# A change to a kernel

A Trainium2 kernel in Tile. Each change is traced through the code before it is run; then its result is given, and at the end why.

## The inputs

From the reference program:

~~~python
D_MODEL = 1024
BATCH = 1
SEQ = 256
DEPTH = 2
GRID_W = 64
CTX_LEN = 256
N_MIXERS = 2
HEAD_DIM = 64
N_HEADS = D_MODEL // HEAD_DIM
DECAY_LORA = 64
AAA_LORA = 64
GATE_LORA = 128
CONV_W = 3
N_EXPERTS = 16
N_GROUPS = 4
EXPERTS_PER_GROUP = N_EXPERTS // N_GROUPS
TOP_K = 2
EXPERT_DIM = 512
N_RWKV = (DEPTH + N_MIXERS - 1) // N_MIXERS
N_SCONV = DEPTH // N_MIXERS
RMS_EPS = 1e-6
GN_EPS = 64e-5
L2_EPS = 1e-12
kernel_name = 'hybrid_rwkv7_shortconv_grouped_moe_prefix_dit'
_drawn_inputs = setup_inputs
def setup_inputs(seed: int = 0) -> dict:
    key = jax.random.key(seed)
    ks = iter(jax.random.split(key, 48))
    def nrm(shape, scale):
        return scale * jax.random.normal(next(ks), shape, jnp.float32)
    def uni(shape, lo, hi):
        return jax.random.uniform(next(ks), shape, jnp.float32, lo, hi)
    d, na, nb = D_MODEL, N_RWKV, N_SCONV
    inv = d ** -0.5
    return {
        'x': nrm((BATCH, SEQ, d), 1.0),
        'c': nrm((BATCH, d), 1.0),
        'ctx': nrm((BATCH, CTX_LEN, d), 1.0),
        'c_ctx': nrm((d,), 1.0),
        'ada_w': nrm((DEPTH, d, 6 * d), 0.5 * inv),
        'ada_b': nrm((DEPTH, 6 * d), 0.01),
        'norm_g': 1.0 + nrm((DEPTH, 2, d), 0.02),
        'rw_mu': uni((na, 6, d), 0.0, 1.0),
        'rw_w_rkv': nrm((na, 3, d, d), inv),
        'rw_w0': uni((na, 2, d), -6.0, -1.0),
        'rw_w1': nrm((na, 2, d, DECAY_LORA), inv),
        'rw_w2': nrm((na, 2, DECAY_LORA, d), 0.1 * DECAY_LORA ** -0.5),
        'rw_a0': nrm((na, 2, d), 0.1),
        'rw_a1': nrm((na, 2, d, AAA_LORA), inv),
        'rw_a2': nrm((na, 2, AAA_LORA, d), 0.5 * AAA_LORA ** -0.5),
        'rw_g1': nrm((na, d, GATE_LORA), inv),
        'rw_g2': nrm((na, GATE_LORA, d), GATE_LORA ** -0.5),
        'rw_k_k': 0.85 + nrm((na, d), 0.05),
        'rw_k_a': 1.0 + nrm((na, d), 0.05),
        'rw_r_k': nrm((na, N_HEADS, HEAD_DIM), 0.1),
        'rw_gn_w': 1.0 + nrm((na, d), 0.02),
        'rw_gn_b': nrm((na, d), 0.01),
        'rw_w_o': nrm((na, d, d), inv),
        'sc_w_in': nrm((nb, d, 3 * d), inv),
        'sc_conv': nrm((nb, CONV_W, d), CONV_W ** -0.5),
        'sc_w_out': nrm((nb, d, d), inv),
        'router_w': nrm((d, N_EXPERTS), inv),
        'router_b': nrm((N_EXPERTS,), 0.01),
        'moe_w_gate': nrm((DEPTH, N_EXPERTS, d, EXPERT_DIM), inv),
        'moe_w_up': nrm((DEPTH, N_EXPERTS, d, EXPERT_DIM), inv),
        'moe_w_down': nrm((DEPTH, N_EXPERTS, EXPERT_DIM, d), EXPERT_DIM ** -0.5),
        'final_g': 1.0 + nrm((d,), 0.02),
    }
def setup_inputs(seed=0):
    import zlib
    import numpy as np
    out = dict(_drawn_inputs(seed))
    spreads = {}
    factors = {'rw_w1': 8.0,
     'rw_w2': 4.591,
     'rw_r_k': 3.033,
     'rw_gn_w': 11.347,
     'rw_gn_b': 40.907,
     'final_g': 23.84}
    for name, (base, spread) in spreads.items():
        noise = np.random.default_rng([zlib.crc32(name.encode()), seed]).standard_normal(out[name].shape)
        drawn = base * np.exp(spread * noise) if base else spread * noise
        out[name] = __import__('jax').numpy.asarray(drawn.astype(out[name].dtype))
    for name, factor in factors.items():
        out[name] = (out[name] * factor).astype(out[name].dtype)
    return out
~~~

## The kernel

This version passes the check below. Parts that the changes do not touch are left out, as marked.

~~~python
# ... lines 1 to 3 stand in the diff
import concourse.tile as tile
from concourse import mybir
F32 = mybir.dt.float32
F32R = mybir.dt.float32r
AF = mybir.ActivationFunctionType
ALU = mybir.AluOpType
AX = mybir.AxisListType
PSUM = bass.MemoryType.PSUM
DRAM = bass.MemoryType.DRAM
D = 1024
T = 256
TC = 256
TT = T + TC
P = 128
NB = D // P
CH = 64
NCH = TT // CH
E = 16
FE = 512
# ... lines 23 to 28 stand in the diff
       ("rb", 16)]
VO = {}
NV = 0
# ... lines 32 to 40 stand in the diff
    CO[_n] = NC
    NC += _w
def _constants():
    c = np.zeros((P, NC), np.float32)
    p = np.arange(P)
    r = p % 64
    def put(name, a):
        a = np.broadcast_to(np.asarray(a, np.float32).reshape(a.shape[0], -1), (P, dict(_CN)[name]))
        c[:, CO[name]:CO[name] + a.shape[1]] = a
    s = np.arange(64)
    one = np.ones((P, 64))
# ... lines 52 to 59 stand in the diff
                           np.concatenate([one, r[:, None] >= s[None]], 1)], 1))
    put("hsel", np.stack([p < 64, p >= 64], 1))
    put("sel", np.stack([p % 32 == 0, p % 32 == 1], 1))
    put("one2", np.ones((P, 2)))
    put("ones", np.ones((P, P)))
    put("tri", p[:, None] < p[None])
    put("iota", np.broadcast_to(p[None], (P, P)))
    put("gidx", np.broadcast_to(4.0 - np.tile(np.arange(4), 2)[None], (P, 8)))
    put("eidx", np.broadcast_to(16.0 - np.tile(np.arange(16), 2)[None], (P, 32)))
    return c
class Kern:
    def __init__(self, tc, nc, io):
        self.tc, self.nc, self.io = tc, nc, io
    def split(self, hi, lo, src):
        self.nc.scalar.copy(hi, src)
        self.nc.vector.tensor_sub(lo, src, hi.bitcast(F32))
    def mm3(self, out, lhs, rhs, start, stop):
        mm = self.nc.tensor.matmul
        mm(out, lhs[0], rhs[0], start=start, stop=False)
        mm(out, lhs[0], rhs[1], start=False, stop=False)
        mm(out, lhs[1], rhs[0], start=False, stop=stop)
    def v(self, name, i=0, n=1):
        return self.vec[:, VO[name] + i:VO[name] + i + n]
    def k(self, name, a=0, b=None):
        w = dict(_CN)[name]
        t, o = (self.cst, 0) if CO[name] < NC1 else (self.cst2, NC1)
        return t[:, CO[name] - o + a:CO[name] - o + (w if b is None else b)]
# ... lines 87 to 89 left out
        ring = self.ring if self.nw % (nb + ne) < nb else self.extra
# ... lines 91 to 99 left out
    def ada(self, l, cg):
# ... lines 101 to 113 left out
        nc.vector.tensor_add(self.mod[l][:, cg * 4:cg * 4 + 4, :],
                             p2[:, 0:8].rearrange("p (q n) -> p q n", n=2),
                             self.v("ada_b", l * 48 + cg * 4, 4).unsqueeze(2).broadcast_to([P, 4, 2]))
    def rms_scale(self, dst, src, n, pool, psum):
# ... lines 118 to 120 left out
        for fb in range(NB):
# ... lines 122 to 133 left out
        for t in range(nt):
            nc.tensor.transpose(pb[:, t * P:t * P + P], rs[:, 2 * t:2 * t + 1].broadcast_to([P, P]), self.k("ident"))
        for fb in range(NB):
# ... lines 137 to 143 left out
    def setup(self, es):
# ... lines 145 to 147 left out
        self.ring = es.enter_context(tc.tile_pool(name="ring", bufs=2))
# ... lines 149 to 152 left out
        self.cst = keep.tile([P, NC1], F32, name="cst")
        nc.scalar.dma_start(self.cst, io["cst"][:, :NC1])
# ... lines 155 to 163 left out
    def rwkv_proj(self):
        tc, nc, io = self.tc, self.nc, self.io
        with ExitStack() as es:
# ... lines 167 to 169 left out
            tmp = es.enter_context(tc.tile_pool(name="p1tmp", bufs=2))
# ... lines 171 to 174 left out
            x = xsp.tile([P, NB, TT], F32, tag="xs", name="x")
# ... lines 176 to 178 left out
            xn = big.tile([P, NB, TT], F32, name="xn")
            xx = big.tile([P, NB, TT], F32, name="xx")
            self.rms_scale(x, x, TT, tmp, ps)
            al, bl = self.mod_cols(0, 0, 0, 0, "l0")
            ac, bc = self.mod_cols(0, 0, 0, 1, "c0")
            for fb in range(NB):
# ... lines 185 to 188 left out
                for lo, hi, w in ((0, TC, TC), (TC, TT, 64)):
# ... lines 190 to 196 left out
            def mixed(which, n):
                lo = TT - n
                hi_t = xsp.tile([P, NB, n], F32R, tag="xs", name=f"xh{which}")
                lo_t = xsp.tile([P, NB, n], F32R, tag="xs", name=f"xl{which}")
                for fb in range(NB):
                    t = tmp.tile([P, TT], F32, tag="mix", name="mix")[:, :n]
# ... lines 203 to 213 left out
            def defer(*gens):
                for g in list(pend):
                    if next(g, 0) == 0:
                        pend.remove(g)
                for g in gens:
                    if next(g, 0) != 0:
                        pend.append(g)
            def proj_fm(which, wi, n, done):
                xh, xl = mixed(which, n)
                for half in range(2):
                    for q in range(2):
                        wh, wl = wsplit(self.wpiece(io["rk"][wi, half][:, 2048 * q:2048 * q + 2048]))
                        wh = wh.rearrange("p (f k m) -> p f k m", f=2, k=NB)
                        wl = wl.rearrange("p (f k m) -> p f k m", f=2, k=NB)
                        for f in range(2):
                            fb = half * 4 + q * 2 + f
# ... lines 230 to 234 left out
            def k_done(fb, pt):
                kt = tmp.tile([P, TT], F32, tag="ko", name="ko", bufs=3)
                nc.vector.tensor_copy(kt, pt)
                nc.scalar.dma_start(self.k_d[fb], kt)
                sq = tmp.tile([P, TT], F32, tag="mix", name="ksq")
                nc.scalar.activation(sq, pt, AF.Square, scale=self.v("k_k", fb))
                yield 1
# ... lines 242 to 250 left out
                nc.scalar.copy(rx, rn.unsqueeze(2).broadcast_to([P, 8, 64]))
                yield 1
                rb = ps2.tile([P, 512], F32, tag="n", name="rnps")
                for t in range(4):
                    nc.tensor.transpose(rb[:, t * P:t * P + P],
                                        rx[:, 2 * t:2 * t + 2, :].rearrange("p a b -> p (a b)"), self.k("ident"))
                kk = tmp.tile([P, TT], F32, tag="kko", name="kko")
                nc.vector.scalar_tensor_tensor(kk, kt, self.v("k_k", fb), rb, op0=ALU.mult, op1=ALU.mult)
                nc.scalar.dma_start(self.kk_d[fb], kk)
            def r_done(fb, pt):
                rt = tmp.tile([P, TT], F32, tag="ro", name="ro")[:, :T]
                nc.vector.tensor_copy(rt, pt)
                nc.scalar.dma_start(self.r_d[fb], rt)
                yield 1
            proj_fm(1, 1, TT, k_done)
            w1 = tmp.tile([P, NB, 3, P], F32, tag="lora1", name="lora1", bufs=1)
            nc.scalar.dma_start(w1, io["lora1"])
            for which, j in ((3, 0), (4, 1), (5, 2)):
                n = TT if j < 2 else T
# ... lines 270 to 281 left out
            proj_fm(0, 0, T, r_done)
            xh, xl = mixed(2, TT)
            for half in range(2):
                for q in range(2):
                    wh, wl = wsplit(self.wpiece(io["wv"][half][:, 2048 * q:2048 * q + 2048]))
                    wh = wh.rearrange("p (k m) -> p k m", k=NB)
                    wl = wl.rearrange("p (k m) -> p k m", k=NB)
                    for tt in range(4):
# ... lines 290 to 294 left out
                        vt = tmp.tile([P, 256], F32, tag="vo", name="vo")
                        nc.vector.tensor_copy(vt, pt)
                        o = half * 512 + q * 256
                        nc.scalar.dma_start(self.v_d[tt * P:tt * P + P, o:o + 256], vt)
    def rwkv_wkv(self, todo):
        tc, nc, io = self.tc, self.nc, self.io
        with ExitStack() as es:
            st = es.enter_context(tc.tile_pool(name="p2st", bufs=1))
            two = es.enter_context(tc.tile_pool(name="p2two", bufs=2))
            four = es.enter_context(tc.tile_pool(name="p2four", bufs=4))
            el = es.enter_context(tc.tile_pool(name="p2el", bufs=1))
            self.ps_ada = pp = es.enter_context(tc.tile_pool(name="p2pp", bufs=2, space=PSUM))
            pq_ = es.enter_context(tc.tile_pool(name="p2pq", bufs=4, space=PSUM))
# ... lines 308 to 313 left out
            al_bd = static([P, NCH, P], "al_bd")
            be_bd = static([P, NCH, P], "be_bd")
            ka_bd = static([P, NCH, P], "ka_bd")
            d_bd = static([P, NCH, P], "d_bd")
            ao_bd = static([P, NCH, P], "ao_bd")
            b_bd = [static([P, NCH, P], f"b_bd{i}") for i in range(4)]
            v_bd = [static([P, NCH, P], f"v_bd{i}") for i in range(2)]
            at_bd = [static([P, NCH, P], f"at_bd{i}", None) for i in range(4)]
            s_bd = [[static([P, P], f"s_bd{d}{i}") for i in range(2)] for d in range(2)]
            peb = [static([P, NCH, 65], f"peb{d}", 1.0) for d in range(2)]
            a_d = static([P, 32, 32], "a_d")
            a_l = static([P, 32, 32], "a_l", None)
            t_l = static([P, 16, 32], "t_l", None)
            t_d = static([P, 32, 16], "t_d", None)
            rst = static([P, NCH, 64], "rst", 1.0)
            nc.gpsimd.memset(rst[:, :, 0:1], 0.0)
            kah = st.tile([P, NB], F32, name="kah")
            kai = st.tile([P, NB], F32, name="kai")
            nc.vector.tensor_scalar_mul(kah, self.v("k_a", 0, 8), 0.5)
            nc.vector.tensor_scalar(kai, kah, -1.0, 1.0, op0=ALU.mult, op1=ALU.add)
            wah = st.tile([P, 32], F32, name="wah")
            nc.vector.tensor_scalar_mul(wah, self.v("w0", 0, 32), 0.5)
            def halves(fn):
                for h in range(2):
                    fn(h, slice(64 * h, 64 * h + 64))
            def c64(t):
                return t.rearrange("p (c t) -> p c t", t=64)
            def pcopy(out, in_):
                nc.gpsimd.tensor_scalar_mul(out, in_, 1.0)
            class Pair:
                pass
            def load(fb):
                q = Pair()
                q.fb = fb
                q.fs = fs = slice(fb * P, fb * P + P)
                q.kt = two.tile([P, TT], F32, tag="kt", name="kt", bufs=1)
# ... lines 350 to 375 stand in the diff
                nc.tensor.matmul(wp, q.l2[:, d, :], self.tw, start=True, stop=True)
                ap_ = pp.tile([P, 512], F32, tag="ada", name="ap_")
                nc.tensor.matmul(ap_, q.l2[:, 2 + d, :], self.ta, start=True, stop=True)
                yield
                ws = el.tile([P, TT], F32, tag="ws", name="ws")
                nc.scalar.activation(ws, wp, AF.Tanh, bias=wah[:, 8 * d + fb:8 * d + fb + 1], scale=0.5)
                at = el.tile([P, TT], F32, tag="at", name="at")
                nc.scalar.activation(at, ap_, AF.Tanh, bias=wah[:, 16 + 8 * d + fb:16 + 8 * d + fb + 1], scale=0.5)
                nc.vector.tensor_scalar_add(ws, ws, 1.0)
                ls = el.tile([P, NCH, 64], F32, tag="ls", name="ls")
                nc.vector.tensor_tensor_scan(out=ls.rearrange("p c t -> p (c t)")[:, ::o],
                                             data0=rst.rearrange("p c t -> p (c t)"), data1=ws[:, ::o],
                                             initial=0.0, op0=ALU.mult, op1=ALU.add)
                pe = peb[d]
                incl = pe[:, :, 0:64] if d else pe[:, :, 1:65]
                excl = pe[:, :, 1:65] if d else pe[:, :, 0:64]
                tot = pe[:, :, 0:1] if d else pe[:, :, 64:65]
                nc.scalar.activation(incl, ls, AF.Exp, scale=-0.5 * CDEC)
                ex = ls
                nc.scalar.activation(ex, ls, AF.Exp, scale=0.5 * CDEC)
                kd = el.tile([P, TT], F32, tag="kd", name="kd")
                nc.vector.tensor_scalar(kd, at, kah[:, fb:fb + 1], kai[:, fb:fb + 1], op0=ALU.mult, op1=ALU.add)
                nc.vector.tensor_mul(kd, kd, q.kt)
                if d == 0:
                    pcopy(q.kdsum, kd[:, TC:])
                else:
                    nc.gpsimd.tensor_add(q.kdsum, q.kdsum, kd[:, TC:])
                    nc.vector.scalar_tensor_tensor(q.kdsum, q.kdsum, self.v("r_k", fb), q.rt,
                                                   op0=ALU.mult, op1=ALU.mult)
                yield
                halves(lambda h, hs: nc.gpsimd.tensor_mul(al_bd[hs, :, 64 * h:64 * h + 64][:, :, ::o],
                                                          c64(q.kk)[hs], excl[hs]))
                q.bk = bk = el.tile([P, NCH, 2, 64], F32, tag="bk", name="bk")
                nc.vector.scalar_tensor_tensor(at, at, 1.0, q.kk, op0=ALU.add, op1=ALU.mult)
                nc.vector.scalar_tensor_tensor(bk[:, :, 0, ::o], c64(at), 0.5, ex, op0=ALU.mult, op1=ALU.mult)
# ... lines 411 to 418 stand in the diff
                nc.vector.tensor_mul(rdl[:, :, 64:], c64(q.rt), incl[:, 4:8])
                q.rd[d] = [rdc, rdl]
                yield
# ... lines 422 to 429 stand in the diff
                    cs = slice(4 * g, 4 * g + 4)
                    pab = pq_.tile([P, 4, P], F32, tag="q", name="pab")
                    for j in range(4):
                        nc.tensor.matmul(pab[:, j], al_bd[:, 4 * g + j],
                                         q.bk[:, 4 * g + j].rearrange("p a t -> p (a t)"), start=True, stop=True)
                    nc.scalar.copy(q.apl[:, d, cs, :], pab[:, :, 0:64])
                    halves(lambda h, hs: nc.vector.tensor_mul(q.b[d][hs, cs, hs], pab[hs, :, 64:], mb[hs]))
                    yield
                    pat = pq_.tile([P, 4, P], F32, tag="q", name="pat")
                    for j in range(4):
                        nc.tensor.transpose(pat[:, j], al_bd[:, 4 * g + j], self.k("ident"))
                    nc.scalar.copy(q.at[d][:, cs], pat)
                    yield
                    for dst, stat, mk in ((q.gq[d][g], be_bd, "maskg"), (q.hk[d][g], ka_bd, "maskh")):
                        pq = pq_.tile([P, 4, P], F32, tag="q", name="pq")[:, :, :w]
                        for j in range(4):
                            nc.tensor.matmul(pq[:, j], stat[:, 4 * g + j], q.rd[d][g][:, j], start=True, stop=True)
                        mq = self.k(mk, P * d, P * d + w).unsqueeze(1).broadcast_to([P, 4, w])
                        if g == 0:
                            nc.scalar.copy(dst, pq)
                        else:
                            nc.vector.tensor_mul(dst, pq, mq)
                        yield
            def inverse(q):
                for b in range(4):
                    qs = slice(32 * b, 32 * b + 32)
                    cs = slice(32 * (b % 2), 32 * (b % 2) + 32)
# ... lines 457 to 463 stand in the diff
                    m, n = kk // 2 + 1, 31 - kk
                    u = el.tile([P, 144], F32, tag="lv", name="lv")
                    u = u[:, :m * n].rearrange("p (c i) -> p c i", i=n)
                    nc.vector.tensor_mul(u, a_l[:, kk:kk + 1, kk + 1:].broadcast_to([P, m, n]),
                                         t_l[:, 0:m, kk:kk + 1].broadcast_to([P, m, n]))
                    nc.vector.tensor_sub(t_l[:, 0:m, kk + 1:], t_l[:, 0:m, kk + 1:], u)
                    yield
                nc.vector.transpose(out=t_d.rearrange("p u j -> p j u"), in_=t_l)
                yield
            def solve(q, d):
                for b in range(4):
                    qs = slice(32 * b, 32 * b + 32)
                    nc.scalar.copy(d_bd[qs, :, qs].rearrange("p c (m a) -> p c m a", a=2),
                                   t_d.rearrange("p (a u) m -> p u m a", a=2)[qs, 8 * d:8 * d + 8])
                for h in range(2):
                    hs = slice(64 * h + 32, 64 * h + 64)
                    nc.vector.tensor_copy(ao_bd[hs, :, 64 * h:64 * h + 32], q.apl[hs, d, :, 0:32])
                def product(g, stat, rhs):
                    w = 64 if g == 0 else P
                    pq = pq_.tile([P, 4, P], F32, tag="q", name="pq")[:, :, :w]
                    for j in range(4):
                        nc.tensor.matmul(pq[:, j], stat[:, 4 * g + j], rhs[:, j], start=True, stop=True)
                    return pq
                y0, u = [None] * 2, [None] * 2
                for g in range(2):
                    w = 64 if g == 0 else P
                    y0[g] = el.tile([P, 4, w], F32, tag=f"y0{g}", name="y0")
                    nc.scalar.copy(y0[g], product(g, d_bd, q.gq[d][g]))
                    yield
                for g in range(2):
                    w = 64 if g == 0 else P
                    u[g] = el.tile([P, 4, w], F32, tag=f"u{g}", name="u")
                    nc.scalar.copy(u[g], product(g, ao_bd, y0[g]))
                    yield
                for g in range(2):
                    nc.vector.tensor_sub(y0[g], y0[g], product(g, d_bd, u[g]))
                    yield
                for g in range(2):
                    nc.vector.tensor_sub(q.rd[d][g], q.rd[d][g], product(g, q.at[d], y0[g]))
                    yield
                    nc.vector.tensor_sub(q.hk[d][g], q.hk[d][g], product(g, q.b[d], y0[g]))
                    yield
            def chain(q):
                q.yt = yt = two.tile([P, 2, P], F32, tag="yt", name="yt")
                po = [[None] * NCH for _ in range(2)]
                def where(i, d):
                    return i // 4, (3 - i % 4 if d else i % 4)
                def hpart(i, d):
                    g, j = where(i, d)
                    m = 64 if g == 0 else P
                    po[d][i] = pc.tile([P, 512], F32, tag="pc", name="po")[:m, :P]
                    nc.tensor.matmul(po[d][i], q.hk[d][g][:, j], q.vbd[:, 4 * g + j], start=True, stop=i == 0)
                for i in range(NCH):
                    for d in range(2):
                        g, j = where(i, d)
                        hpart(i, d)
                        p = po[d][i]
                        if i > 0:
                            nc.tensor.matmul(p, q.rd[d][g][:, j], s_bd[d][i % 2], start=False, stop=True)
                        if i < NCH - 1:
                            sn = s_bd[d][(i + 1) % 2]
                            nc.vector.tensor_copy(sn[0:64, 0:64], p[0:64, 0:64])
                            nc.scalar.copy(sn[64:, 64:], p[0:64, 64:])
                        if g == 1:
                            y = yt[64 * (j % 2):64 * (j % 2) + 64, j // 2, :]
                            if i < 6:
                                nc.scalar.copy(y, p[64:, :])
                            else:
                                nc.vector.tensor_add(y, y, p[64:, :])
                        yield
            def finish(q):
                fb = q.fb
                pbn = pp.tile([P, 512], F32, tag="ada", name="pbn")
                for a in range(2):
                    nc.tensor.matmul(pbn[:, 2 * a:2 * a + 2], q.kdsum[:, a * P:a * P + P], self.k("hsel"),
                                     start=True, stop=True)
                bn = el.tile([P, 4], F32, tag="bn", name="bn")
                nc.vector.tensor_copy(bn, pbn[:, 0:4])
                y4 = q.yt.rearrange("p a (h v) -> p (a h) v", h=2)
                bv = el.tile([P, 4, 64], F32, tag="bv", name="bv")
                nc.gpsimd.tensor_mul(bv, q.vt.rearrange("p a (h v) -> p (a h) v", h=2),
                                     bn.unsqueeze(2).broadcast_to([P, 4, 64]))
                yield
                nc.vector.tensor_add(y4, y4, bv)
                mean = el.tile([P, 4], F32, tag="mean", name="mean")
                nc.vector.tensor_reduce(mean, y4, axis=AX.X, op=ALU.add)
                nc.vector.tensor_scalar_mul(mean, mean, 1.0 / 64)
                nc.vector.tensor_sub(y4, y4, mean.unsqueeze(2).broadcast_to([P, 4, 64]))
                nc.vector.tensor_mul(bv, y4, y4)
                nc.vector.tensor_reduce(mean, bv, axis=AX.X, op=ALU.add)
                nc.scalar.activation(mean, mean, AF.Sqrt, bias=self.eps_gn, scale=1.0 / 64)
                nc.vector.reciprocal(mean, mean)
                nc.vector.tensor_mul(y4, y4, mean.unsqueeze(2).broadcast_to([P, 4, 64]))
                yield
                pyt = pp.tile([P, 512], F32, tag="ada", name="pyt")
                for a in range(2):
                    nc.tensor.transpose(pyt[:, a * P:a * P + P], q.yt[:, a, :], self.k("ident"))
                pg = pp.tile([P, 512], F32, tag="ada", name="pg")
                nc.tensor.matmul(pg[:, :T], q.g2, self.sg, start=True, stop=True)
                yg = self.yg[:, fb, :]
                nc.vector.tensor_scalar(yg, pyt[:, :T], self.v("gn_w", fb), self.v("gn_b", fb),
                                        op0=ALU.mult, op1=ALU.add)
                nc.vector.tensor_mul(yg, yg, pg[:, :T])
                yield
            def adas(n):
                for _ in range(n):
                    if todo:
                        self.ada(*todo.pop(0))
                        yield
            def seq(*gens):
                for g in gens:
                    yield from g
            def late(n, gen):
                for _ in range(n):
                    yield
                yield from gen
            def drive(*gw):
                gens = [[g, w, 0.0] for g, w in gw if g is not None]
                while gens:
                    x = min(gens, key=lambda x: x[2])
                    try:
                        next(x[0])
                        x[2] += 1.0 / x[1]
                    except StopIteration:
                        gens.remove(x)
            def front(q):
# ... lines 590 to 615 stand in the diff
            assert not todo
    def dense(self, tiles, act, pool, psum, done, base=0):
        for half, src in enumerate(tiles):
            for q in range(2):
                w = self.wpiece(src[:, 2048 * q:2048 * q + 2048])
                h = pool.tile([P, 2, NB, P], F32R, tag="wh", name="wh")
                l = pool.tile([P, 2, NB, P], F32R, tag="wl", name="wl")
                self.split(h, l, w.rearrange("p (f k m) -> p f k m", f=2, k=NB))
                for f in range(2):
                    fo = half * 4 + q * 2 + f
                    pt = psum.tile([P, 512], F32, tag="proj", name="dps")[:, :T]
                    for kc in range(NB):
                        self.mm3(pt, (h[:, f, kc], l[:, f, kc]), (act[0][:, kc], act[1][:, kc]),
                                 kc == 0, kc == NB - 1)
                    done(fo, pt)
    def residual(self, l, which, fb, h, pt):
        self.nc.vector.scalar_tensor_tensor(h[:, fb, :], pt, self.mod[l][:, which * 8 + fb, 0:1], h[:, fb, :],
                                            op0=ALU.mult, op1=ALU.add)
    def run(self, stop=None):
        tc, nc, io = self.tc, self.nc, self.io
        with ExitStack() as es:
            self.setup(es)
            dr = es.enter_context(tc.tile_pool(name="dr", bufs=1, space=DRAM))
            self.k_d = dr.tile([NB, P, TT], F32, name="k_d")
            self.kk_d = dr.tile([NB, P, TT], F32, name="kk_d")
            self.r_d = dr.tile([NB, P, T], F32, name="r_d")
            self.v_d = dr.tile([TT, D], F32, name="v_d")
            h = self.keep.tile([P, NB, T], F32, name="h")
            with ExitStack() as e2:
                mid = e2.enter_context(tc.tile_pool(name="mid", bufs=1))
                self.tw = mid.tile([P, TT], F32, name="tw")
                self.ta = mid.tile([P, TT], F32, name="ta")
                self.sg = mid.tile([P, T], F32, name="sg")
# ... lines 649 to 652 left out
                with ExitStack() as e3:
# ... lines 654 to 656 left out
                    yh = pool.tile([P, NB, T], F32R, name="yh", bufs=1)
                    yl = pool.tile([P, NB, T], F32R, name="yl", bufs=1)
# ... lines 659 to 666 left out
            self.cst2 = self.keep.tile([P, NC - NC1], F32, name="cst2")
            nc.scalar.dma_start(self.cst2, io["cst"][:, NC1:])
# ... lines 669 to 679 left out
            with ExitStack() as e4:
                pool = e4.enter_context(tc.tile_pool(name="fin", bufs=2))
                psum = e4.enter_context(tc.tile_pool(name="finps", bufs=2, space=PSUM))
                hn = pool.tile([P, NB, T], F32, name="hn", bufs=1)
                self.rms_scale(hn, h, T, pool, psum)
# ... lines 685 to 687 left out
    def conv(self, h):
        tc, nc, io = self.tc, self.nc, self.io
        with ExitStack() as es:
# ... lines 691 to 694 left out
            xn = one.tile([P, NB, T], F32, name="xn1")
            xh = one.tile([P, NB, T], F32R, name="xh1")
            xl = one.tile([P, NB, T], F32R, name="xl1")
            u = one.tile([P, NB, T], F32, name="u1")
            oh = one.tile([P, NB, T], F32R, name="oh1")
            ol = one.tile([P, NB, T], F32R, name="ol1")
            self.rms_scale(xn, h, T, pool, psum)
# ... lines 702 to 710 left out
            def b_done(fo, pt):
                c = pool.tile([P, T], F32, tag="mix", name="cvo")
# ... lines 713 to 727 left out
    def route(self, h2, pool, psum):
# ... lines 729 to 739 left out
        nc.vector.tensor_add(sel.rearrange("p (t e) -> p t e", t=2), s.rearrange("p (t e) -> p t e", t=2),
                             self.v("rb", 0, 16).unsqueeze(1).broadcast_to([P, 2, 16]))
# ... lines 742 to 749 left out
        def first_max(oh, val, n, idx, tag):
# ... lines 751 to 754 left out
            nc.vector.tensor_tensor(out=o3, in0=v3, in1=m.unsqueeze(2).broadcast_to([P, 2, n]), op=ALU.is_equal)
            nc.vector.tensor_mul(oh, oh, idx)
            nc.vector.tensor_reduce(m, o3, axis=AX.X, op=ALU.max)
            nc.vector.tensor_tensor(out=o3, in0=idx.rearrange("p (t n) -> p t n", n=n),
                                    in1=m.unsqueeze(2).broadcast_to([P, 2, n]), op=ALU.is_equal)
        gh = tl(8, "r_gh")
        first_max(gh, gs, 4, self.k("gidx"), "g")
        ghb = gh.unsqueeze(2).broadcast_to([P, 8, 4])
# ... lines 763 to 766 left out
        nc.vector.tensor_add(selm.rearrange("p (g e) -> p g e", e=4), selm.rearrange("p (g e) -> p g e", e=4),
                             low[:, 0:8].unsqueeze(2).broadcast_to([P, 8, 4]))
# ... lines 769 to 781 left out
        nc.vector.tensor_mul(c3, c3, den.unsqueeze(2).broadcast_to([P, 2, 16]))
# ... lines 783 to 796 left out
    def moe(self, l, h):
        tc, nc, io = self.tc, self.nc, self.io
        with ExitStack() as es:
# ... lines 800 to 804 left out
            with ExitStack() as e2:
                pre = e2.enter_context(tc.tile_pool(name="mop", bufs=2))
                pps = e2.enter_context(tc.tile_pool(name="mopps", bufs=2, space=PSUM))
                h2 = pre.tile([P, NB, T], F32, name="h2", bufs=1)
                self.rms_scale(h2, h, T, pre, pps)
# ... lines 810 to 814 left out
                for t in range(2):
                    for q in range(2):
                        pt = pps.tile([P, 512], F32, tag="m", name="h2tp")
                        for i in range(4):
                            nc.tensor.transpose(pt[:, i * P:i * P + P], h2[:, q * 4 + i, t * P:t * P + P],
                                                self.k("ident"))
# ... lines 821 to 823 left out
            acc = psa.tile([P, NB, T], F32, name="acc")
            ws = es.enter_context(tc.tile_pool(name="mows", bufs=4))
# ... lines 826 to 836 left out
            def gates(g, i, e):
                pt = ps.tile([P, 512], F32, tag="m", name="gps")
                for t in range(2):
                    nc.tensor.transpose(pt[:, t * P:t * P + P], g[:, t, i].bitcast(F32), self.k("ident"))
                st = pool.tile([P, T], F32R, tag="st", name="st")
                nc.scalar.copy(st, pt[:, :T])
                for t in range(2):
                    nc.tensor.matmul(pt[:, T:T + 1], g[:, t, i].bitcast(F32), cmb[:, t * E + e:t * E + e + 1],
                                     start=t == 0, stop=t == 1)
                gw = pool.tile([P, 1], F32, tag="gw", name="gw")
                nc.vector.tensor_copy(gw, pt[:, T:T + 1])
# ... lines 848 to 868 left out
            def wparts(w):
                wh = ws.tile([P, 2, 512], F32R, tag="wh", name="wh")
                wl = ws.tile([P, 2, 512], F32R, tag="wl", name="wl")
# ... lines 872 to 893 left out
            def down(e, sg, gw, st):
                pt = ps.tile([P, 4, P], F32, tag="m", name="hetp")
                for k in range(4):
                    nc.tensor.transpose(pt[:, k], sg[:, k * P:k * P + P], self.k("ident"))
# ... lines 898 to 915 left out
            prev = mid = None
            for e in range(E + 2):
                nxt = None
                if e < E:
                    cur = gx
                    nxt = up(e, *cur)
                if e % 2 == 1 and e + 1 < E:
                    gx = gather(e + 1)
                if prev is not None:
                    scatter(*prev, e - 2 == 0, e - 2 == E - 1)
                    prev = None
                if mid is not None:
                    prev = down(e - 1, *mid)
                mid = nxt
            over = nc.values_load(cnti[0:1, 0:1], min_val=0, max_val=T,
                                  skip_runtime_bounds_check_because="a count of the T tokens")
            with tc.If(over > P):
                for e in range(E):
# ... lines 934 to 957 left out
                    for k in range(4):
                        nc.tensor.transpose(pt[:, k], sg[:, k * P:k * P + P], self.k("ident"))
# ... lines 960 to 973 left out
def host_inputs(inp):
    f = {k: np.asarray(v, np.float32) if np.asarray(v).dtype != np.float32 else np.asarray(v)
         for k, v in inp.items()}
    def blocks(w, nf):
        kc, m = w.shape[0] // P, w.shape[1]
        return np.ascontiguousarray(
            w.reshape(kc, P, m // (nf * P), nf, P).transpose(2, 1, 3, 0, 4)).reshape(m // (nf * P), P, -1)
    def moving(w, n):
        kc, m = w.shape[0] // P, w.shape[1]
        return np.ascontiguousarray(w.reshape(kc, P, m // n, n).transpose(2, 1, 0, 3)).reshape(m // n, P, -1)
    a = {}
    a["x"] = np.ascontiguousarray(np.concatenate([f["ctx"][0], f["x"][0]], 0).T.reshape(NB, P, TT)
# ... lines 986 to 989 left out
    vec = np.concatenate([z.reshape(-1, P).T for z in cols]
                         + [np.broadcast_to(f["router_b"][None], (P, E))], 1)
    a["vec"] = np.ascontiguousarray(vec)
    a["cst"] = _constants()
    a["ada"] = np.stack([moving(f["ada_w"][l], 512) for l in range(2)])
    a["lora1"] = np.ascontiguousarray(
        np.concatenate([f["rw_w1"][0][0], f["rw_w1"][0][1], f["rw_a1"][0][0], f["rw_a1"][0][1], f["rw_g1"][0]], 1)
        .reshape(NB, P, 3 * P).transpose(1, 0, 2)).reshape(P, -1)
    def second(w, d):
        z = np.zeros((P, D), np.float32)
        z[64 * d:64 * d + 64] = w[d]
        return z
    l2 = np.stack([second(f["rw_w2"][0], 0), second(f["rw_w2"][0], 1), second(f["rw_a2"][0], 0),
                   second(f["rw_a2"][0], 1), f["rw_g2"][0]], 1)
    a["lora2"] = np.ascontiguousarray(l2.reshape(P, 5, NB, P).transpose(2, 0, 1, 3)).reshape(NB, P, -1)
    a["rk"] = np.stack([blocks(f["rw_w_rkv"][0][i], 4) for i in range(2)])
    wv = f["rw_w_rkv"][0][2]
    a["wv"] = np.ascontiguousarray(wv.reshape(NB, P, 2, 2, 256).transpose(2, 1, 3, 0, 4)).reshape(2, P, -1)
    a["router"] = np.ascontiguousarray(f["router_w"].reshape(NB, P, E).transpose(1, 0, 2)).reshape(P, -1)
    a["sc_in"] = blocks(f["sc_w_in"][0], 4)
    a["sc_out"] = blocks(f["sc_w_out"][0], 4)
    for n, m in (("wg", "moe_w_gate"), ("wu", "moe_w_up"), ("wd", "moe_w_down")):
        w = f[m]
        kc, nh = w.shape[2] // P, w.shape[3] // 512
        a[n] = np.ascontiguousarray(w.reshape(2, E, kc, P, nh, 512).transpose(0, 1, 3, 4, 2, 5)).reshape(2, E, P, -1)
# ... lines 1015 to 1018 left out
def kernel(**inputs):
    import concourse.bacc as bacc
    from concourse.bass_utils import run_bass_kernel_spmd
# ... lines 1022 to 1027 left out
    io["out"] = nc.dram_tensor("out_0", (P, NB * T), F32, kind="ExternalOutput").ap()
# ... lines 1029 to 1031 left out
    o = np.asarray(r.results[0]["out_0"]).reshape(P, NB, T)
    return np.ascontiguousarray(o.transpose(2, 1, 0)).reshape(1, T, D)
~~~

## The check

Each version is built for the chip and then run in the instruction-level simulator with its race detector on. The run must end, and the outputs must be finite and agree with the reference within bounds. A version can fail by a data race, a semaphore race, a deadlock, NaN or inf, wrong values, a read of memory that it has not written, or a refusal by the build. The simulator fills memory that was never written with NaN and refuses most reads of bytes that still belong to an earlier tile. Tile gives a tile its slot at its first write; tiles of one tag take their slots in the order in which the code first writes them, while other ready work may be reordered; a deadlock over slots is found when the kernel is built.

## Change 1, to the kernel above

~~~diff
--- before.py
+++ after.py
@@ -1,3 +1,4 @@
+import itertools
 from contextlib import ExitStack
 import numpy as np
 import concourse.bass as bass
@@ -23,6 +24,7 @@
 EPS_RMS = 1e-6
 EPS_GN = 64e-5
 EPS_L2 = 1e-24
+SPLIT = 14
 CDEC = float(np.exp(-0.5))
 _VN = [("c", 8), ("c_ctx", 8), ("ada_b", 96), ("norm_g", 32), ("mu", 48), ("w0", 16), ("a0", 16),
        ("k_k", 8), ("k_a", 8), ("r_k", 8), ("gn_w", 8), ("gn_b", 8), ("conv", 24), ("final_g", 8),
@@ -32,9 +34,9 @@
 for _n, _w in _VN:
     VO[_n] = NV
     NV += _w
-_CN = [("ident", 128), ("i2", 64), ("maskb", 128), ("unit", 512), ("maskg", 256), ("maskh", 256),
+_CN = [("ident", 128), ("i2", 64), ("maskb", 128), ("unit", 2), ("maskg", 256), ("maskh", 256),
        ("hsel", 2), ("sel", 2), ("one2", 2), ("ones", 128), ("tri", 128), ("iota", 128), ("gidx", 8), ("eidx", 32)]
-NC1 = 128 + 64 + 128 + 512 + 256 + 256 + 2 + 2 + 2
+NC1 = 128 + 64 + 128 + 2 + 256 + 256 + 2 + 2 + 2
 CO = {}
 NC = 0
 for _n, _w in _CN:
@@ -52,8 +54,7 @@
     put("ident", np.eye(P))
     put("i2", r[:, None] == s[None])
     put("maskb", np.stack([s[None] < r[:, None], s[None] > 63 - r[:, None]], 1))
-    m = np.arange(16)
-    put("unit", (s[None, None, :32] == 2 * m[None, :, None] + (p % 32 // 16)[:, None, None]))
+    put("unit", np.stack([p % 32 < 16, p % 32 >= 16], 1))
     put("maskg", np.stack([np.concatenate([one, r[:, None] <= s[None]], 1),
                            np.concatenate([one, 63 - r[:, None] >= s[None]], 1)], 1))
     put("maskh", np.stack([np.concatenate([one, r[:, None] <= s[None]], 1),
@@ -350,26 +351,26 @@
                 nc.sync.dma_start(q.kt, self.k_d[fb])
                 q.kk = two.tile([P, TT], F32, tag="kkh", name="kkh", bufs=1)
                 nc.sync.dma_start(q.kk, self.kk_d[fb])
-                q.l2 = two.tile([P, 4, P], F32, tag="l2", name="l2")
+                q.l2 = two.tile([P, 4, P], F32, tag="l2", name="l2", bufs=1)
                 nc.sync.dma_start(q.l2, io["lora2"][fb].rearrange("p (a b) -> p a b", b=P)[:, :4])
-                q.rt = two.tile([P, T], F32, tag="rt", name="rt")
+                q.rt = two.tile([P, T], F32, tag="rt", name="rt", bufs=1)
                 nc.sync.dma_start(q.rt, self.r_d[fb])
                 q.kdsum = two.tile([P, T], F32, tag="kdsum", name="kdsum", bufs=3)
+                q.apl = two.tile([P, 2, NCH, 64], F32, tag="apl", name="apl", bufs=1)
+                q.b = [b_bd[2 * (fb % 2) + d] for d in range(2)]
+                q.at = [at_bd[2 * (fb % 2) + d] for d in range(2)]
                 q.rd, q.gq, q.hk = [None] * 2, [None] * 2, [None] * 2
                 return q
             def load_late(q):
                 fb, fs = q.fb, q.fs
-                q.vt = two.tile([P, 2, P], F32, tag="vt", name="vt", bufs=3)
+                q.vt = two.tile([P, 2, P], F32, tag="vt", name="vt", bufs=2)
                 nc.sync.dma_start(q.vt, self.v_d[TC:TT, fs].rearrange("(a p) f -> p a f", p=P))
-                q.g2 = two.tile([P, P], F32, tag="g2", name="g2", bufs=3)
+                q.g2 = two.tile([P, P], F32, tag="g2", name="g2", bufs=2)
                 nc.sync.dma_start(q.g2, io["lora2"][fb][:, 4 * P:])
                 q.vbd = v_bd[fb % 2]
                 halves(lambda h, hs: nc.sync.dma_start(
                     q.vbd[hs, :, hs], self.v_d[:, fb * P + 64 * h:fb * P + 64 * h + 64]
                     .rearrange("(c s) f -> s c f", s=64)))
-                q.apl = two.tile([P, 2, NCH, 64], F32, tag="apl", name="apl", bufs=1)
-                q.b = [b_bd[2 * (fb % 2) + d] for d in range(2)]
-                q.at = [at_bd[2 * (fb % 2) + d] for d in range(2)]
             def elementwise(q, d):
                 fb, o = q.fb, -1 if d else 1
                 wp = pp.tile([P, 512], F32, tag="ada", name="wp")
@@ -411,8 +412,8 @@
                 nc.vector.tensor_mul(bk[:, :, 1, :], c64(kd), ex)
                 halves(lambda h, hs: nc.scalar.copy(be_bd[hs, :, hs], bk[hs, :, 0, :]))
                 halves(lambda h, hs: nc.vector.tensor_copy(ka_bd[hs, :, hs], bk[hs, :, 1, :]))
-                rdc = four.tile([P, 4, 64], F32, tag="rdc", name="rdc", bufs=5)
-                rdl = four.tile([P, 4, P], F32, tag="rdl", name="rdl", bufs=5)
+                rdc = four.tile([P, 4, 64], F32, tag="rdc", name="rdc", bufs=6)
+                rdl = four.tile([P, 4, P], F32, tag="rdl", name="rdl", bufs=6)
                 i2b = self.k("i2").unsqueeze(1).broadcast_to([P, 4, 64])
                 nc.gpsimd.tensor_mul(rdc, i2b, tot[:, 0:4].broadcast_to([P, 4, 64]))
                 nc.gpsimd.tensor_mul(rdl[:, :, 0:64], i2b, tot[:, 4:8].broadcast_to([P, 4, 64]))
@@ -422,8 +423,8 @@
             def pre(q, d):
                 q.gq[d] = [four.tile([P, 4, 64], F32, tag="gqc", name="gqc"),
                            four.tile([P, 4, P], F32, tag="gql", name="gql")]
-                q.hk[d] = [four.tile([P, 4, 64], F32, tag="hkc", name="hkc"),
-                           four.tile([P, 4, P], F32, tag="hkl", name="hkl")]
+                q.hk[d] = [four.tile([P, 4, 64], F32, tag="hkc", name="hkc", bufs=6),
+                           four.tile([P, 4, P], F32, tag="hkl", name="hkl", bufs=6)]
                 mb = self.k("maskb", 64 * d, 64 * d + 64).unsqueeze(1).broadcast_to([P, 4, 64])
                 for g in range(2):
                     w = 64 if g == 0 else P
@@ -457,7 +458,10 @@
                     nc.scalar.copy(a_d.rearrange("p (a u) j -> p a u j", a=2)[qs],
                                    q.apl.rearrange("p d c t -> p (d c) t")[qs, :, cs].unsqueeze(1)
                                    .broadcast_to([32, 2, 16, 32]))
-                nc.gpsimd.tensor_scalar_mul(t_l, self.k("unit").rearrange("p (m r) -> p m r", r=32), 1.0)
+                nc.gpsimd.memset(t_l, 0.0)
+                for a in range(2):
+                    pcopy(t_l.rearrange("p m r -> p (m r)")[:, a:a + 511:34],
+                          self.k("unit", a, a + 1).broadcast_to([P, 16]))
                 nc.vector.transpose(out=a_l, in_=a_d.rearrange("p u j -> p j u"))
                 yield
                 for kk in range(31):
@@ -590,26 +594,25 @@
                 yield from pre(q, 0)
                 yield from elementwise(q, 1)
                 yield from pre(q, 1)
+            def every(q):
+                yield from elementwise(q, 0)
+                yield from front(q)
             cur = load(0)
+            for _ in every(cur):
+                pass
             load_late(cur)
-            for _ in elementwise(cur, 0):
-                pass
-            for _ in seq(front(cur), inverse(cur)):
-                pass
             nxt = load(1)
-            for _ in elementwise(nxt, 0):
-                pass
+            drive((inverse(cur), 33), (every(nxt), 21))
             prev = None
             for fb in range(NB):
+                inv = late(0, inverse(nxt)) if nxt else iter(())
+                half = itertools.islice(inv, SPLIT)
+                drive((seq(solve(cur, 0), solve(cur, 1)), 20), (half, SPLIT),
+                      (finish(prev) if prev else None, 3), (adas(1), 1))
                 if nxt:
                     load_late(nxt)
-                back = seq(solve(cur, 0), solve(cur, 1))
-                drive((back, 20), (front(nxt) if nxt else None, 19), (late(6, finish(prev)) if prev else None, 10))
                 nn = load(fb + 2) if fb + 2 < NB else None
-                ahead = elementwise(nn, 0) if nn else None
-                if ahead:
-                    next(ahead)
-                drive((chain(cur), 16), (inverse(nxt) if nxt else None, 33), (ahead, 2), (adas(3), 3))
+                drive((chain(cur), 16), (inv, 33 - SPLIT), (every(nn) if nn else None, 21), (adas(2), 2))
                 prev, cur, nxt = cur, nxt, nn
             for _ in finish(prev):
                 pass
~~~

### Trace

1. The diff in order:
 - Imports `itertools`; adds `SPLIT = 14`.
 - `unit` shrinks from 512 columns to 2, and `NC1` follows. `_constants` now stores two half-masks.
 - `load`: `l2` and `rt` go to one slot. `q.apl` (bufs=1), `q.b` and `q.at` are now set here.
 - `load_late`: `vt` and `g2` go from 3 slots to 2.
 - `rdc`/`rdl` go from 5 to 6; `hkc`/`hkl` from 4 to 6.
 - `inverse`: `t_l` is built by a memset and two strided copies.
 - Driver: `every(q)` is elementwise plus both `pre` passes. It runs one pair earlier, beside `inverse(cur)` in the prologue and beside `chain(cur)` in the loop. `inverse(nxt)` is cut at 14 steps.

2. Constant. The old mask was 1 where column r = 2m + (p%32//16), over a flat index 32m + r. The new columns are `a:a+511:34`. For a=0 they are 0, 34, ..., 510, and for a=1 they are 1, 35, ..., 511. That is 16 each, at 34m + a = 32m + (2m + a). Column 0 of `unit` is p%32<16 and column 1 is the rest, which reproduces the old mask. The memset clears all other columns, and the GPSIMD operands are in SBUF. `self.k("unit", a, a + 1)` is [P,1], broadcast to [P,16], which matches the slice.

3. `NC1` = 128+64+128+2+256+256+2+2+2 covers the names from `ident` to `one2`. `ones` then starts exactly at `NC1`, so the tests in `k` still hold.

4. Space. Constants save 510·4 = 2040 B, `l2` 2048, `rt` 1024, `vt` 1024, `g2` 512: 6648 B in all. Added: `rdc` 1024, `rdl` 2048, `hkc` 2048, `hkl` 4096 = 9216 B. Growth in this phase is 2568 B. The statics helper and the other pools are partly left out, so no total can be formed.

5. Does the split of `inverse(nxt)` damage `t_d`, which `solve(cur)` reads? `inverse` yields 1 + 31 + 1 = 33 times. The first 14 steps write `a_d`, `t_l`, `a_l` and the first 13 levels. `t_d` is written by `nc.vector.transpose(out=t_d...)` only at step 33, in the second drive, after both solves. `islice` stops at 14 without consuming a fifteenth step, and `inv` continues with 19. Values are kept.

6. Shared statics. `every(nn)` for fb+2 writes the same `b_bd`/`at_bd` as `cur`, but after both solves of `cur` in code. `gqc`/`gql` with 4 slots hold two pairs, and those of `cur` are last read in its solve. `hk` and `rd` need three pairs of two, which is the new 6. `vt`/`g2`: `finish(prev)` comes before `load_late(nxt)`, so two slots serve. `adas` gives 1+2 per iteration, as 3 before.

7. Now `apl`, one slot. Writer: `nc.scalar.copy(q.apl[:, d, cs, :], pab[:, :, 0:64])` in `pre`. Readers: `inverse`, and in `solve` `nc.vector.tensor_copy(ao_bd[hs, :, 64 * h:64 * h + 32], q.apl[hs, d, :, 0:32])`. So pair 0's slot is released only after `solve(cur, 1)` has made its d=1 copy.

8. The prologue: `every(cur)` fills `apl` of pair 0. Then `drive((inverse(cur), 33), (every(nxt), 21))` runs all of `every(nxt)` before any `solve(cur)` is written. Pair 1's `apl` therefore has its first write while pair 0's `apl` still has readers to come. Can later ready work free it, by reordering? The `solve(cur, 0)` copy into `ao_bd` depends on pair 0's `apl` and can go. The `solve(cur, 1)` copy overwrites the single static `ao_bd`, so it must follow the d=0 `product(g, ao_bd, y0[g])` matmuls. Those need PSUM tiles of tag "q", both for themselves and for the `y0` products before them.

9. Who holds tag "q", with `bufs=4` in `pq_`? In `every(nxt)` the order is, per d and g: `pab`, `pat`, two `pq`. With pair 1's `apl` unable to get its slot:
 - d0 g0: `pab` is written; its copy to `apl` waits. One slot held. `pat` and both `pq` pass through the others (their destinations `q.at`, `gq`, `hk` have room).
 - d0 g1: second `pab` held.
 - d1 g0: `elementwise(nxt, 1)` does not read `apl`, so it goes on; third `pab` held. One slot still circulates for `pat`, `pq`, `pq`.
 - d1 g1: the fourth `pab` takes the last slot and waits for the same `apl`. All four are held.
 - d1 g1 `pat` has no slot.

10. Tiles of one tag are first written in code order, so every `product` of `solve(cur, 0)` stands behind that `pat`. The cycle is: `apl` of pair 1 waits for the d=1 read in `solve(cur, 1)`; that waits for the d=0 `ao_bd` products; those wait for a "q" slot behind `pat`; all "q" slots wait for the `apl` copies. No schedule breaks it, because each edge is a slot, an ordering within one tag, or a data dependency.

11. Does this count also condemn the version before? There `back` (10 yields per solve) ran beside `front(nxt)` at weights 20 and 19. `pre(nxt, 0)` yields 8 times, with `pab` at its steps 1 and 5, and the third `pab` comes only after the yields of `elementwise(nxt, 1)`, at about step 12. The d=1 `ao_bd` copy is written at step 11 of `back`. So two slots were held, two remained for the d=0 products, and the copy could run. The old interleaving therefore closes, while the new one holds four.

12. Does the loop repeat it? `every(nn)` beside `chain(cur)` writes `apl` of pair fb+2 before `solve(nxt)` reads pair fb+1's, so the same four-slot block would recur. The prologue meets it first.

13. Weighing: the mask, the split, the static buffers and the other slot counts hold. The `apl` tag with one slot, now needed by two live pairs, closes a cycle through the four "q" slots on every schedule. The forecast is a deadlock over slots, found at build time, before any data race or value could appear.

Verdict before the run: it deadlocks (chance of passing: 4 in 100).

### Result

The version deadlocked.

~~~text
DeadlockException: Deadlock detected!
Tile g2_3154 (needed by I-3155, InstDMACopy from kernel.py::369) is waiting for a slot of tag 'g2' (without tag= or offset=, a tile's tag is its name) of pool 'p2two' (bufs=2); all of that tag's slots are held by g2_2046, g2_2549.
Tile apl_2059 (needed by I-2121, InstTensorCopy from kernel.py::436) is waiting for a slot of tag 'apl' (without tag= or offset=, a tile's tag is its name) of pool 'p2two' (bufs=1); all of that tag's slots are held by apl_1866.
Tile kkh_3160 (needed by I-3161, InstDMACopy from kernel.py::353) is waiting for a slot of tag 'kkh' (without tag= or offset=, a tile's tag is its name) of pool 'p2two' (bufs=1); all of that tag's slots are held by kkh_2555.
Tile pat_2314 (needed by I-2315, InstMatmult from kernel.py::441) is waiting for a slot of tag 'q' of pool 'p2pq' (bufs=4); all of that tag's slots are held by pab_2116, pab_2163, pab_2259, pab_2303.
Tile bk_2800 (needed by I-2802, InstTensorScalarPtr from kernel.py::411) is waiting for a slot of tag 'bk' (without tag= or offset=, a tile's tag is its name) of pool 'p2el' (bufs=1); all of that tag's slots are held by bk_2618.
Tile w_3353 (needed by I-3354, InstDMACopy from kernel.py::93) is waiting for a slot of tag 'w' (without tag= or offset=, a tile's tag is its name) of pool 'ring' (bufs=2); all of that tag's slots are held by w_3181, w_3187.
Tile vt_3757 (needed by I-3758, InstDMACopy from kernel.py::367) is waiting for a slot of tag 'vt' (without tag= or offset=, a tile's tag is its name) of pool 'p2two' (bufs=2); all of that tag's slots are held by vt_2547, vt_3152.
Tile kt_3763 (needed by I-3764, InstDMACopy from kernel.py::351) is waiting for a slot of tag 'kt' (without tag= or offset=, a tile's tag is its name) of pool 'p2two' (bufs=1); all of that tag's slots are held by kt_3158.
[cut]
~~~

## Trying a fix

Steps 7 to 10 found it: apl_2059 waits on apl_1866, pat_2314 on pab_2116, pab_2163, pab_2259 and pab_2303. Only the blocks that solve reads must outlive inverse, so those get separate rows per pair parity, within the old 4096 bytes. The message is cut.

~~~diff
--- before.py
+++ after.py
@@ -318,4 +318,5 @@
             d_bd = static([P, NCH, P], "d_bd")
             ao_bd = static([P, NCH, P], "ao_bd")
+            ap_off = static([P, 2, NCH, 32], "ap_off", None)
             b_bd = [static([P, NCH, P], f"b_bd{i}") for i in range(4)]
             v_bd = [static([P, NCH, P], f"v_bd{i}") for i in range(2)]
@@ -357,5 +358,5 @@
                 nc.sync.dma_start(q.rt, self.r_d[fb])
                 q.kdsum = two.tile([P, T], F32, tag="kdsum", name="kdsum", bufs=3)
-                q.apl = two.tile([P, 2, NCH, 64], F32, tag="apl", name="apl", bufs=1)
+                q.apl = two.tile([P, 2, NCH, 32], F32, tag="apl", name="apl", bufs=1)
                 q.b = [b_bd[2 * (fb % 2) + d] for d in range(2)]
                 q.at = [at_bd[2 * (fb % 2) + d] for d in range(2)]
@@ -434,5 +435,10 @@
                         nc.tensor.matmul(pab[:, j], al_bd[:, 4 * g + j],
                                          q.bk[:, 4 * g + j].rearrange("p a t -> p (a t)"), start=True, stop=True)
-                    nc.scalar.copy(q.apl[:, d, cs, :], pab[:, :, 0:64])
+                    for b in range(4):
+                        qs = slice(32 * b, 32 * b + 32)
+                        nc.scalar.copy(q.apl[qs, d, cs, :], pab[qs, :, 32 * (b % 2):32 * (b % 2) + 32])
+                    for h in range(2):
+                        r = 64 * h + 32 * (q.fb % 2)
+                        nc.scalar.copy(ap_off[r:r + 32, d, cs, :], pab[64 * h + 32:64 * h + 64, :, 0:32])
                     halves(lambda h, hs: nc.vector.tensor_mul(q.b[d][hs, cs, hs], pab[hs, :, 64:], mb[hs]))
                     yield
@@ -455,7 +461,6 @@
                 for b in range(4):
                     qs = slice(32 * b, 32 * b + 32)
-                    cs = slice(32 * (b % 2), 32 * (b % 2) + 32)
                     nc.scalar.copy(a_d.rearrange("p (a u) j -> p a u j", a=2)[qs],
-                                   q.apl.rearrange("p d c t -> p (d c) t")[qs, :, cs].unsqueeze(1)
+                                   q.apl.rearrange("p d c t -> p (d c) t")[qs].unsqueeze(1)
                                    .broadcast_to([32, 2, 16, 32]))
                 nc.gpsimd.memset(t_l, 0.0)
@@ -482,5 +487,6 @@
                 for h in range(2):
                     hs = slice(64 * h + 32, 64 * h + 64)
-                    nc.vector.tensor_copy(ao_bd[hs, :, 64 * h:64 * h + 32], q.apl[hs, d, :, 0:32])
+                    r = 64 * h + 32 * (q.fb % 2)
+                    nc.vector.tensor_copy(ao_bd[hs, :, 64 * h:64 * h + 32], ap_off[r:r + 32, d])
                 def product(g, stat, rhs):
                     w = 64 if g == 0 else P
~~~

`apl` is now read only at the first step of `inverse`, written before the next pair's `pab` copies, so those drain and tag "q" circulates. `ap_off` rows alternate by pair, and a parity is rewritten only after both solves that read it. Two 2048-byte tiles replace one of 4096, so space does not grow. The new risks are copies that shift rows by 32 partitions, the left-out `static` helper, and the change's own growth of 2568 bytes. Chance of passing: 77 in 100.

The patched version passed the check.

The pass confirms that the build's cycle is gone and that the values hold; the patched version was not run on a chip. The patch cures the fault for the check and keeps the change's overlap. It gives up one copy per `pab` for six smaller ones. `static`, whose body is left out, was only named as a risk. One `ao_bd` per direction would likely also free `apl`, for 4096 B more; that is untested.

## Why change 1 failed

The deciding rule is that tiles of one tag are first written in code order, so a consumer written later cannot take a `q` slot ahead of a blocked producer, even to free what blocks it. It comes from the stated slot behaviour of the builder; the message shows the slots held and the tiles that wait for them, not the rule itself.

On a chip. The build stops while the instructions are being ordered, so no program exists and nothing reaches a chip.

The trace in hindsight. The forecast was right, with the right cause. Steps 8 to 10 decided it.

Recounted: `every` makes four `pab` tiles, `solve` yields 10 times, and `inverse` 33. Step 11 holds: the d=1 copy comes at 10/20 = 0.50, before the third `pab` at 11/19 = 0.58. The growth of step 4 is 9216 − 6648 = 2568 B.

Step 4 left the space total open because of left-out lines. The patched version keeps the same growth, with 2048 + 2048 B in place of the 4096 B of `apl`, and it builds, so that growth fits. The recurrence in step 12 was not run by itself; in the patched version it cannot arise, because `apl` is last read at the first step of `inverse(nxt)`, which is written before `every(nn)`.

To carry over. When a producer stage is moved ahead of the last reader of a tile whose tag then has no free slot, count the slots of other tags that its blocked writes would hold, and check whether that reader, or anything it waits for, needs a slot of one of those tags.
